# A change to a kernel

A Trainium2 kernel in raw Bass. Each change is traced through the code before it is run; then its result is given, and at the end why.

## The inputs

From the reference program:

~~~python
D_MODEL = 1024
BATCH = 1
SEQ = 1024
DEPTH = 1
DEC_BATCH = 8
DEC_SEQ = 8
PAST_LEN = 4096
PAGE_SIZE = 128
HEAD_DIM = 64
DILATED_GROUPS = ((128, 1), (512, 4), (2048, 16))
N_GROUPS = 3
H_A = 4
H_B = 4
D_A = N_GROUPS * H_A * HEAD_DIM
D_A_OUT = H_A * HEAD_DIM
D_B = H_B * HEAD_DIM
D_FF = 2816
CONV_W = 3
ROPE_THETA = 10000.0
EPS = 1e-6
Q_BLOCK = 128
SB_BIAS_INIT = -8.0
D_IN = 3 * D_A + 3 * D_B + 2 * D_MODEL
SPLITS = (D_A, 2 * D_A, 3 * D_A, 3 * D_A + D_B, 3 * D_A + 2 * D_B, 3 * D_A + 3 * D_B)
kernel_name = "hybrid_dilated_stickbreak_decoder_step"
_drawn_inputs = setup_inputs
def setup_inputs(seed: int = 0) -> dict:
    key = jax.random.key(seed)
    ks = jax.random.split(key, 24)
    f32 = jnp.float32
    def nrm(k, shape, scale):
        return jax.random.normal(k, shape, f32) * scale
    n_pages = PAST_LEN // PAGE_SIZE
    n_used = DEC_BATCH * n_pages
    n_pool = n_used + max(1, n_used // 4)
    perm = jax.random.permutation(ks[0], n_pool)
    page_table = perm[:n_used].reshape(DEC_BATCH, n_pages).astype(jnp.int32)
    win = [min(w, PAST_LEN) for (w, _) in DILATED_GROUPS]
    return {
        "x_prompt": nrm(ks[1], (BATCH, SEQ, D_MODEL), 1.0),
        "x_sample": nrm(ks[2], (DEC_BATCH, DEC_SEQ, D_MODEL), 1.0),
        "cache_kva1": nrm(ks[3], (DEPTH, DEC_BATCH, win[0], 2, H_A, HEAD_DIM), 1.0),
        "cache_kva2": nrm(ks[4], (DEPTH, DEC_BATCH, win[1], 2, H_A, HEAD_DIM), 1.0),
        "cache_kva3": nrm(ks[5], (DEPTH, DEC_BATCH, win[2], 2, H_A, HEAD_DIM), 1.0),
        "cache_kvb": nrm(ks[6], (DEPTH, n_pool, PAGE_SIZE, 2, H_B, HEAD_DIM), 1.0),
        "cache_conv": nrm(ks[7], (DEPTH, DEC_BATCH, CONV_W - 1, 2 * D_FF), 1.0),
        "page_table": page_table,
        "norm1_g": 1.0 + nrm(ks[8], (DEPTH, D_MODEL), 0.02),
        "w_in": nrm(ks[9], (DEPTH, D_MODEL, D_IN), D_MODEL ** -0.5),
        "b_gate": nrm(ks[10], (DEPTH, 2 * D_MODEL), 0.02),
        "w_proj_a": nrm(ks[11], (DEPTH, D_A_OUT, D_MODEL), D_A_OUT ** -0.5),
        "w_proj_b": nrm(ks[12], (DEPTH, D_B, D_MODEL), D_B ** -0.5),
        "w_o": nrm(ks[13], (DEPTH, D_MODEL, D_MODEL), D_MODEL ** -0.5),
        "norm2_g": 1.0 + nrm(ks[14], (DEPTH, D_MODEL), 0.02),
        "w_up": nrm(ks[15], (DEPTH, D_MODEL, 2 * D_FF), D_MODEL ** -0.5),
        "conv_w": nrm(ks[16], (DEPTH, CONV_W, 2 * D_FF), CONV_W ** -0.5),
        "conv_b": nrm(ks[17], (DEPTH, 2 * D_FF), 0.02),
        "w_down": nrm(ks[18], (DEPTH, D_FF, D_MODEL), D_FF ** -0.5),
        "sb_bias": SB_BIAS_INIT + nrm(ks[20], (DEPTH, H_B), 0.1),
        "norm_f_g": 1.0 + nrm(ks[19], (D_MODEL,), 0.02),
    }
def setup_inputs(seed=0):
    import zlib
    import numpy as np
    out = dict(_drawn_inputs(seed))
    spreads = {}
    factors = {'cache_kvb': 25.984,
     'norm1_g': 2.986,
     'b_gate': 8.0,
     'w_proj_b': 26.384,
     'norm2_g': 2.781,
     'conv_b': 3.682,
     'sb_bias': 64.0,
     'norm_f_g': 8.059}
    for name, (base, spread) in spreads.items():
        noise = np.random.default_rng([zlib.crc32(name.encode()), seed]).standard_normal(out[name].shape)
        drawn = base * np.exp(spread * noise) if base else spread * noise
        out[name] = __import__('jax').numpy.asarray(drawn.astype(out[name].dtype))
    for name, factor in factors.items():
        out[name] = (out[name] * factor).astype(out[name].dtype)
    return out
~~~

## The kernel

This version passes the check below. Parts that the changes do not touch are left out, as marked.

~~~python
from contextlib import ExitStack, contextmanager
import concourse.bass as bass
import numpy as np
from concourse import mybir
F32 = mybir.dt.float32
F32R = mybir.dt.float32r
I32 = mybir.dt.int32
ALU = mybir.AluOpType
ACT = mybir.ActivationFunctionType
AX = mybir.AxisListType
ds = bass.ds
P = 128
D = 1024
KD = D // P
SEQ = 1024
QT = SEQ // P
NB = 8
NS = 8
SROWS = NB * NS
ROWS = SEQ + SROWS
RT = QT + 1
HD = 64
PAST = 4096
PAGE = 128
PAGES = PAST // PAGE
# ... lines 26 to 29 left out
WCH = 512
# ... lines 31 to 33 left out
SLOTS = 4
Z_MAX = 41.0
SCALE = HD ** -0.5
# ... lines 37 to 41 left out
ROWCHUNKS = ((0, CHUNK), (CHUNK, 2 * CHUNK), (2 * CHUNK, ROWS))
FRONT = 2 * CHUNK
def past_wait(eng, K):
    eng.sem_inc(K["passed"], 1)
def rows_of(t):
    return SROWS if isinstance(t, int) and t == QT else P
def tile_rows(t):
    return ds(t * P, rows_of(t))
# ... lines 50 to 56 stand in the diff
    cos, sin = np.cos(ang), np.sin(ang)
    cos = np.concatenate([cos, cos], 1).astype(np.float32).reshape(RT, P, HD).transpose(1, 0, 2)
    sin = np.concatenate([-sin, sin], 1).astype(np.float32).reshape(RT, P, HD).transpose(1, 0, 2)
    a = np.arange(P)
    query, key = a[:, None], a[None, :]
    mask = np.where(np.stack([key >= query, key <= query, (key <= query) & (key // 64 == query // 64)], 1), 0.0, BIG).astype(np.float32)
    q = np.arange(P) % NS
    group, column = a // (4 * NS), a % (4 * NS)
    dec = np.full((P, 4 * P), BIG, np.float32)
# ... lines 66 to 70 left out
    for g, dil in enumerate(DILATIONS):
        delta = q[:, None] - np.arange(NS)[None, :]
        c0 = 3 * P + 4 * NS + NS * g
        dec[:, c0:c0 + NS] = np.where((delta >= 0) & (delta % dil == 0) & (group[:, None] == 0), 0.0, dec[:, c0:c0 + NS])
    later = (a[:, None] >= a[None, :]).astype(np.float32)
    strict = np.where(a[:, None] < a[None, :], 0.0, BIG).astype(np.float32)
    strict01 = (a[:, None] < a[None, :]).astype(np.float32)
    b, j = np.arange(SROWS)[:, None] // NS, np.arange(SROWS)[:, None] % NS
    col = np.arange(NB * 4 * NS)[None, :]
    own = np.zeros((P, NB * 4 * NS), np.float32)
    own[:SROWS] = (b == col // (4 * NS)) & (j < col % NS)
    same = column[:, None] == column[None, :]
    after = (same & (group[:, None] > group[None, :])).astype(np.float32)
    fold = (column[:, None] == np.arange(4 * NS)[None, :]).astype(np.float32)
    c = np.ascontiguousarray
    return {
        "ident": np.eye(P, dtype=np.float32), "later": later, "ones": np.ones((P, P), np.float32),
        "own01": own, "own": np.where(own > 0, 0.0, BIG).astype(np.float32),
        "strict": strict, "strict01": strict01,
        "cos": c(cos).reshape(P, RT * HD), "sin": c(sin).reshape(P, RT * HD),
        "maskp": mask.reshape(P, 3 * P), "maskd": dec, "after": after, "every": same.astype(np.float32), "fold": fold,
    }
class Store:
    def __init__(self, nc, ctx, stage):
        self.nc, self.ctx, self.stage, self.sems = nc, ctx, stage, []
    def sb(self, name, shape, dt=F32):
        return self.ctx.enter_context(self.nc.sbuf_tensor(f"{self.stage}_{name}", shape, dt))
    def psum(self, name, cols):
        return self.ctx.enter_context(self.nc.psum_tensor(f"{self.stage}_{name}", [P, cols], F32))
    def sem(self, name):
        self.sems.append(self.nc.alloc_semaphore(f"{self.stage}_{name}"))
        return self.sems[-1]
# ... lines 103 to 109 left out
def front_stage(nc, K, a, o, hT_hi, hT_lo, zs, gs, copied):
    with stage(nc, "fr") as s:
        w_in, b_gate = a["w_in"], a["b_gate"]
        XS = 3
        work = s.sb("work", [P, (XS + 2) * D])
        xt = work[:, 0:XS * D].rearrange("p (u d) -> p u d", u=XS)
        xn = work[:, XS * D:(XS + 2) * D].rearrange("p (u d) -> p u d", u=2)
        gt = work[:, 0:2 * ROWS].rearrange("p (u r) -> p u r", u=2)
        gain = s.sb("gain", [P, D])
        ss, var, std, r, t1, t2, rstd = (s.sb(n, [P, RT]) for n in ("ss", "var", "std", "r", "t1", "t2", "rstd"))
        cos_t, sin_t = s.sb("cos", [P, RT * HD]), s.sb("sin", [P, RT * HD])
        raw = s.sb("raw", [P, 2, KD, WCH])
        w_hi, w_lo = s.sb("w_hi", [P, 2, KD, WCH], F32R), s.sb("w_lo", [P, 2, KD, WCH], F32R)
# ... lines 123 to 128 stand in the diff
        gbank = [ps[:, 0:1536], ps[:, 1536:3072]]
        x_in, gain_in, rope_in, bg_in = [s.sem(f"x_in{i}") for i in range(XS)], s.sem("gain_in"), s.sem("rope_in"), s.sem("bg_in")
        first_in, raw_in = [s.sem(f"first_in{i}") for i in range(4)], [s.sem(f"raw_in{i}") for i in range(2)]
# ... lines 132 to 137 stand in the diff
        g_stored = [s.sem(f"g_stored{i}") for i in range(2)]
        PLAIN, ROPED, NG = 3, 3, 2 * D // WCH
        NZ = PLAIN + ROPED
# ... lines 141 to 146 stand in the diff
            def load_x(t):
                n = rows_of(t)
                if t >= XS:
                    sp.wait_ge(xn_ready, t - XS + 1)
                sp.dma_start(xt[0:n, t % XS, :], a["x"][t * P:t * P + n, :]).then_inc(x_in[t % XS], 16)
            load_x(0)
            sp.dma_start(gain[:, :], a["norm1_g"].partition_broadcast(P)).then_inc(gain_in, 16)
            load_x(1)
            load_x(2)
            sp.dma_start(cos_t[:, :], a["cos"]).then_inc(rope_in, 16)
            sp.dma_start(sin_t[:, :], a["sin"]).then_inc(rope_in, 16)
            load_x(3)
# ... lines 159 to 177 stand in the diff
        def _(pool):
            for i in range(4):
                pool.dma_start(raw[:, 0, 2 * i:2 * i + 2, :], w_view[:, 2 * i:2 * i + 2, column[0]:column[0] + WCH]).then_inc(first_in[i], 16)
            pool.dma_start(bg[:, :], b_gate).then_inc(bg_in, 16)
# ... lines 182 to 187 stand in the diff
        def _(act):
            def square(t):
                n = rows_of(t)
                act.wait_ge(x_in[t % XS], 16 * (t // XS + 1))
                if t >= 2:
                    act.wait_ge(tp_ready, t - 1)
                act.activation(xn[0:n, t % 2, :], xt[0:n, t % XS, :], ACT.Square, accum_out=ss[0:n, t:t + 1]).then_inc(ss_ready, 1)
            def root(t):
                act.wait_ge(var_ready, t + 1)
                act.activation(std[:, t:t + 1], var[:, t:t + 1], ACT.Sqrt).then_inc(std_ready, 1)
# ... lines 198 to 203 stand in the diff
            def first_head(i):
                act.wait_ge(first_in[i], 16)
                act.activation(w_hi[:, 0, 2 * i:2 * i + 2, :], raw[:, 0, 2 * i:2 * i + 2, :], ACT.Copy).then_inc(hi_done, 1)
            def head(p):
# ... lines 208 to 218 stand in the diff
            root(0)
            first_head(0)
            square(1)
            first_head(1)
            root(1)
            h_head(0)
            first_head(2)
# ... lines 226 to 229 left out
            for t in range(RT):
                if t + 3 < RT:
                    square(t + 3)
                if t + 2 < RT:
                    h_head(t + 2)
                if t + 3 < RT:
                    root(t + 3)
                copy(0, t)
# ... lines 238 to 247 stand in the diff
            act.wait_ge(bg_in, 16)
            for c in range(NG):
                for j in range(4):
                    g = c * 4 + j
                    act.wait_ge(g_ready, g + 1)
                    if g >= 2:
                        act.wait_ge(g_stored[g % 2], 16 * (g // 2))
                    act.activation(pieces(gt[:, g % 2, 0:FRONT]), front(gbank[g % 2]), ACT.Sigmoid,
                                   bias=bg[:, g:g + 1]).then_inc(g_done, 1)
                    act.activation(gt[:, g % 2, FRONT:ROWS], back(gbank[g % 2]), ACT.Sigmoid,
                                   bias=bg[:, g:g + 1]).then_inc(g_done, 1)
                if NZ + c + 2 < NCH:
                    head(NZ + c + 2)
        @block.vector
        def _(dve):
            def variance(t):
                dve.wait_ge(ss_ready, t + 1)
                dve.tensor_scalar(var[:, t:t + 1], ss[:, t:t + 1], 1.0 / D, EPS, ALU.mult, ALU.add).then_inc(var_ready, 1)
            def inverse(t):
# ... lines 267 to 274 left out
                dve.tensor_scalar(t1[:, c], t2[:, c], -0.5, 1.5, ALU.mult, ALU.add).then_inc(chain, 1)
# ... lines 276 to 278 left out
            def scale(t):
                n = rows_of(t)
# ... lines 281 to 284 left out
            def h_rest(t):
                n, u = rows_of(t), t % 2
                dve.wait_ge(h_hi_done, t + 1)
                dve.tensor_tensor(hT_lo[:, :, t * P:t * P + n],
                                  tp[:, u * D:(u + 1) * D].rearrange("p (k r) -> p k r", k=KD)[:, :, 0:n],
                                  hT_hi[:, :, t * P:t * P + n].bitcast(F32), ALU.subtract).then_inc(h_lo_done, 1)
            def first_rest(i):
                dve.wait_ge(hi_done, i + 1)
                dve.tensor_tensor(w_lo[:, 0, 2 * i:2 * i + 2, :], raw[:, 0, 2 * i:2 * i + 2, :],
                                  w_hi[:, 0, 2 * i:2 * i + 2, :].bitcast(F32), ALU.subtract).then_inc(lo_done, 1)
            def rest(p):
# ... lines 296 to 317 stand in the diff
            inverse(0)
            scale(0)
            variance(1)
            first_rest(0)
            first_rest(1)
            h_rest(0)
            inverse(1)
# ... lines 325 to 332 left out
                variance(t)
                h_rest(t - 1)
                inverse(t)
                scale(t)
            h_rest(RT - 1)
            rest(1)
            rest(2)
# ... lines 340 to 348 stand in the diff
        def _(pe):
            def turn(t):
                n, u = rows_of(t), t % 2
                pe.wait_ge(xn_ready, t + 1)
                if t >= 2:
                    pe.wait_ge(h_lo_done, t - 1)
                for k in range(KD):
                    last = pe.transpose(tp[:, u * D + k * P:u * D + k * P + n], xn[0:n, u, k * P:(k + 1) * P],
# ... lines 357 to 363 stand in the diff
                    pe.wait_ge(h_lo_done, t + 1)
                if i >= 3 and i - 3 < PLAIN * RT:
# ... lines 366 to 377 stand in the diff
            turn(0)
            turn(1)
            for t in range(RT):
                project(0, t)
                if t + 2 < RT:
                    turn(t + 2)
            for p in range(1, NZ):
                for t in range(RT):
                    project(p, t)
            pe.wait_ge(rope_parts, 3 * ROPED * RT)
            for g in range(4 * NG):
                c, j = NZ + g // 4, g % 4
# ... lines 390 to 393 left out
                transposed_product(pe, gbank[g % 2], [
                    (w[:, c % 2, k, j * P:(j + 1) * P], h[:, k, :])
                    for k in range(KD) for w, h in three_passes(w_hi, w_lo, hT_hi, hT_lo)]).then_inc(g_ready, 1)
# ... lines 397 to 403 left out
def back(banks, a=FRONT, b=ROWS):
# ... lines 405 to 412 left out
def copy_new_rows(eng, o, zs, copied):
    n = 0
    for g, w in enumerate(WINDOWS):
        w = min(w, SEQ)
        for part, c0 in enumerate((KA + 256 * g, VA + 256 * g)):
            cols = slice(part * 256, part * 256 + 256)
            eng.dma_start(o[f"p{g + 1}"][:, cols], zs[SEQ - w:SEQ, c0:c0 + 256]).then_inc(copied, 16)
            eng.dma_start(o[f"s{g + 1}"][:, WINDOWS[g] - NS:WINDOWS[g], cols],
                          zs[SEQ:ROWS, c0:c0 + 256].rearrange("(b i) c -> b i c", i=NS)).then_inc(copied, 16)
            n += 2
    eng.dma_start(o["pb"], zs[0:SEQ, KB:ZC]).then_inc(copied, 16)
    eng.dma_start(o["sb"], zs[SEQ:ROWS, KB:ZC]).then_inc(copied, 16)
    eng.wait_ge(copied, 16 * (n + 2))
def class_tiles(rows, g, part):
# ... lines 427 to 431 left out
    by_class = rows.rearrange("(i t r) c -> r i t c", t=QT, r=2)
    return [((slice(64 * part, 64 * part + 64), slice(0, QT)), by_class[part])]
def prompt_dilated_stage(nc, K, a, o, zs, ls, oTd):
    with stage(nc, "pd") as s:
        qrow, krow = s.sb("qrow", [P, 2, QT, 256]), s.sb("krow", [P, 2, QT, 256])
        vrow = s.sb("vrow", [P, 3, QT, 256])
        qk = s.sb("qk", [P, 3, QT, 4, P])
        mask = s.sb("mask", [P, 3 * P])
        UNITS = [(g, t) for g in range(3) for t in range(QT)]
# ... lines 441 to 445 left out
        oT = s.sb("oT", [P, 2, SEQ])
        mx, nm, den, lden, lse, share = (s.sb(n, [P, 2, 3, QT, 2]) for n in ("mx", "nm", "den", "lden", "lse", "share"))
        every = s.sb("every", [P, 2, 3, QT, 3, 2])
        top, total, least = s.sb("top", [P, 3 * QT, 2]), s.sb("total", [P, 3 * QT, 2]), s.sb("least", [P, 3 * QT, 2])
        sbank, tbank, obank = s.psum("sbank", 2048), s.psum("tbank", 1024), s.psum("obank", 1024)
        q_in, k_in = [s.sem(f"q_in{i}") for i in range(4)], [s.sem(f"k_in{i}") for i in range(4)]
        v_in = [s.sem(f"v_in{i}") for i in range(2)]
        mask_in, turned, moved, s_ready, s_done, nm_done, exp_done, scaled = (s.sem(n) for n in (
            "mask_in", "turned", "moved", "s_ready", "s_done", "nm_done", "exp_done", "scaled"))
        lden_done, lse_done, chain, tops_done, powers_done, share_done = (s.sem(n) for n in (
            "lden_done", "lse_done", "chain", "tops_done", "powers_done", "share_done"))
        ls_stored, every_in = [s.sem(f"ls_stored{i}") for i in range(2)], [s.sem(f"every_in{i}") for i in range(2)]
        v_done, o_done, o_stored, copied = (s.sem(n) for n in ("v_done", "o_done", "o_stored", "copied"))
# ... lines 459 to 463 left out
        def load_rows(eng, dst, c0, row_in):
            for i, (g, part) in enumerate(LOADS):
                if g == 2:
                    eng.wait_ge(turned, QT)
                rows = zs[0:SEQ, c0 + g * 256:c0 + g * 256 + 256]
# ... lines 469 to 471 left out
        def load_values(eng, groups, landed):
            for g in groups:
                for p in range(2):
                    for (ps, ts), src in class_tiles(zs[0:SEQ, VA + g * 256:VA + g * 256 + 256], g, p):
                        eng.dma_start(vrow[ps, g, ts, :], src).then_inc(landed, 16)
        @block.sync
        def _(sp):
# ... lines 479 to 492 left out
            for hp in range(2):
                sp.wait_ge(o_done, 2 * hp + 2)
                sp.dma_start(oTd[:, hp, 0:SEQ], oT[:, hp, :]).then_inc(o_stored, 16)
# ... lines 496 to 504 left out
        def _(act):
            act.preload_act_table_set(EXP_LN)
            def move(e, dst, n):
                act.wait_ge(turned, e + 1)
                act.activation(dst, tbank[:, e % 2 * 512:e % 2 * 512 + n], ACT.Copy).then_inc(moved, 1)
# ... lines 510 to 544 left out
        def _(dve):
# ... lines 546 to 563 left out
            def shares(hp):
# ... lines 565 to 571 left out
                dve.tensor_tensor(x, x, top[:, :, :].unsqueeze(2).to_broadcast([P, 3 * QT, 3, 2]), ALU.subtract).then_inc(tops_done, 1)
                dve.wait_ge(powers_done, hp + 1)
                dve.tensor_tensor(total[:, :, :], x[:, :, 0, :], x[:, :, 1, :], ALU.add).then_inc(chain, 1)
                dve.wait_ge(chain, c + 3)
                dve.tensor_tensor(total[:, :, :], total[:, :, :], x[:, :, 2, :], ALU.add).then_inc(chain, 1)
# ... lines 577 to 609 left out
        def _(pe):
# ... lines 611 to 641 left out
            def values(n):
# ... lines 643 to 651 left out
                for j, kt in enumerate(keys):
                    for h in range(2):
# ... lines 654 to 656 left out
                        if g == 0:
                            last = pe.matmul(obank[part, t * P:t * P + P], v, p, start=(t % 4 == 0 and j == 0), stop=False,
                                             skip_group_check=True)
                        elif g == 1:
                            r, half = t // 2, t % 2
# ... lines 662 to 682 left out
def prompt_stick_stage(nc, K, G, a, zs, oTd, extra_pool):
    with stage(nc, "ps") as s:
# ... lines 685 to 691 left out
        zbank, tbank, obank = s.psum("zbank", 2048), s.psum("tbank", 1024), s.psum("obank", 1024)
        row_in = [s.sem(f"row_in{t}") for t in range(QT)]
        small_in, bias_done, turned, moved, o_ready, o_done, o_stored = (s.sem(n) for n in (
            "small_in", "bias_done", "turned", "moved", "o_ready", "o_done", "o_stored"))
        z_ready, z_done, odds_done, soft_done, scanned, left_done, a_done = (s.sem(n) for n in (
# ... lines 697 to 719 left out
        def _(sp):
            sp.dma_start(strict[:, :], a["strict"]).then_inc(small_in, 16)
            sp.dma_start(bias[:, :], a["sb_bias"].partition_broadcast(P)).then_inc(small_in, 16)
            for t in range(QT):
                sp.dma_start(rows[:, t, :], zs[t * P:t * P + P, QB:ZC]).then_inc(row_in[t], 16)
            sp.dma_start(G["table"][:, :], a["page_table"]).then_inc(G["table_in"], 16)
            sp.wait_ge(row_in[QT - 1], 16)
# ... lines 727 to 729 left out
            sp.dma_start(oTd[:, 2:4, 0:SEQ], oT[:, :, :]).then_inc(o_stored, 16)
# ... lines 731 to 739 left out
        def _(act):
            act.preload_act_table_set(EXP_LN)
            act.wait_ge(small_in, 32)
            def move_rows(t):
                e = t_at["rows", t]
                act.wait_ge(turned, e + 1)
                act.activation(qk[:, t, :, :].rearrange("p j c -> p (j c)"), tbank[:, e % 2 * 512:e % 2 * 512 + 512],
                               ACT.Copy).then_inc(moved, 1)
            def move_weights(p, w):
                e, n = t_at[p, w], 2 * P * turned_blocks(p, w)
                act.wait_ge(turned, e + 1)
                act.activation(aT[:, e % 3, 0:n], tbank[:, e % 2 * 512:e % 2 * 512 + n], ACT.Copy).then_inc(moved, 1)
# ... lines 752 to 781 left out
        def _(dve):
# ... lines 783 to 785 left out
            def exponents(p):
# ... lines 787 to 789 left out
                for w in range(waves[p]):
                    c, i = wave_cols(p, w), w_at[p] + w
                    dve.wait_ge(z_ready, i + 1)
# ... lines 793 to 797 left out
            def scan(n):
# ... lines 799 to 802 left out
                dve.tensor_tensor_scan(out=suffix[:, n % 4, 0:L][:, ::-1], data0=soft[:, n % 4, 0:L][:, ::-1],
                                       data1=K["ones"][:, 0:1].to_broadcast([P, L]), initial=0.0,
                                       op0=ALU.add, op1=ALU.mult).then_inc(scanned, 1)
# ... lines 806 to 825 left out
        def _(pe):
# ... lines 827 to 835 left out
            def scores(p):
                qt, hp = PAIRS[p]
                pe.wait_ge(moved, t_at["rows", qt] + 1)
                for w in range(waves[p]):
# ... lines 840 to 851 left out
                    last.then_inc(z_ready, 1)
# ... lines 853 to 863 left out
            def values(p, w):
# ... lines 865 to 868 left out
                for j in range(turned_blocks(p, w)):
                    kt = 2 * w + j
                    for h in range(2):
                        part, v = slice(h * HD, h * HD + HD), 512 + (2 * hp + h) * HD
                        last = pe.matmul(obank[part, p % 2 * 512:p % 2 * 512 + P], rows[:, kt, v:v + HD],
                                         aT[:, e % 3, (2 * j + h) * P:(2 * j + h) * P + P], start=(kt == 0), stop=(kt == qt),
                                         skip_group_check=True)
# ... lines 876 to 889 left out
def load_pages(eng, G, a, groups, first, last, consumed=None):
    for k in range(first, last):
        u, half = k % SLOTS, k % 2 * (PAGES // 2)
# ... lines 893 to 895 left out
        for g in groups:
# ... lines 897 to 902 left out
            else:
# ... lines 904 to 908 left out
                eng.dma_start(pages[:, half + 4 * g:half + 4 * g + (4 if g < 3 else 1), :], src).then_inc(G["page_in"][u][g], 16)
def sample_stage(nc, K, G, a, zs, oTd):
    with stage(nc, "sm") as s:
        C = 4 * NS
# ... lines 913 to 917 left out
        after, same = s.sb("after", [P, P]), s.sb("same", [P, P])
# ... lines 919 to 935 left out
        tbank, zbank, obank = s.psum("tbank", 1024), s.psum("zbank", 1024), s.psum("obank", 512)
        abank, xbank, ybank = s.psum("abank", 512), s.psum("xbank", 512), s.psum("ybank", 512)
        rows_in, small_in, own_in, vnew_in = (s.sem(n) for n in ("rows_in", "small_in", "own_in", "vnew_in"))
        rows_turned, zeroed, padded, chain_a, chain_d, new_z_ready, sum_ready, bias_done = (s.sem(n) for n in (
            "rows_turned", "zeroed", "padded", "chain_a", "chain_d", "new_z_ready", "sum_ready", "bias_done"))
        spread_done, total_ready, total_done = (s.sem(n) for n in ("spread_done", "total_ready", "total_done"))
        turned, moved = s.sem("turned"), [s.sem("act_moved"), s.sem("dve_moved")]
        z_ready, z_done, odds_done, soft_done, scanned, left_done, a_done = (s.sem(n) for n in (
            "z_ready", "z_done", "odds_done", "soft_done", "scanned", "left_done", "a_done"))
        carry_ready, nbias_done, factor_done, a_turned, a_moved, v_done = (s.sem(n) for n in (
            "carry_ready", "nbias_done", "factor_done", "a_turned", "a_moved", "v_done"))
        nm_done, mx_turned, top_found, top_done, top_spread, peak_done, share_done, least_done = (s.sem(n) for n in (
            "nm_done", "mx_turned", "top_found", "top_done", "top_spread", "peak_done", "share_done", "least_done"))
        near_done, o_done, x_ready, x_done, o_stored = (s.sem(n) for n in ("near_done", "o_done", "x_ready", "x_done", "o_stored"))
# ... lines 950 to 960 left out
        def _(sp):
            sp.dma_start(rows[:, 0:ZC], zs[SEQ:ROWS, :]).then_inc(rows_in, 16)
            sp.dma_start(bias[:, :], a["stick_bias"]).then_inc(small_in, 16)
            sp.dma_start(bias4[:, :], a["sb_bias"].partition_broadcast(P)).then_inc(own_in, 16)
            sp.dma_start(own[:, :], a["own"][0:SROWS, :]).then_inc(own_in, 16)
            sp.dma_start(own01[:, :], a["own01"][0:SROWS, :]).then_inc(own_in, 16)
            sp.dma_start(new_v[:, :], zs[SEQ:ROWS, VB:VB + 256]).then_inc(own_in, 16)
# ... lines 968 to 971 left out
            for g in range(3):
                sp.dma_start(vnew[C + g * NS:C + (g + 1) * NS, :, :],
                             zs[SEQ:ROWS, VA + g * 256:VA + g * 256 + 256].rearrange("(b i) c -> i b c", i=NS)).then_inc(vnew_in, 16)
            load_pages(sp, G, a, (0, 1), 2, STEPS, v_done)
            sp.wait_ge(x_done, 4 * 2 * NB)
            sp.dma_start(oTd[:, 2:4, SEQ:ROWS], oT[:, :, :]).then_inc(o_stored, 16)
            sp.dma_start(oTd[:, 0:2, SEQ:ROWS], oT_a[:, :, :]).then_inc(o_stored, 16)
# ... lines 979 to 983 left out
        def move(eng, k, e):
# ... lines 985 to 987 left out
            if k:
                eng.wait_ge(z_ready, k)
            dst, src = kt[:, u, e // 2, 0:n], tbank[:, u * 512:u * 512 + n]
            if u == 0:
                eng.activation(dst, src, ACT.Copy).then_inc(moved[0], 1)
# ... lines 993 to 1047 left out
        def _(dve):
            dve.memset(qpad[:, :, :, :], 0.0).then_inc(zeroed, 1)
            dve.wait_ge(own_in, 64)
            dve.tensor_copy(bias_c[:, :].rearrange("p (h i) -> p h i", i=NS),
                            bias4[:, :].unsqueeze(2).to_broadcast([P, 4, NS])).then_inc(bias_done, 1)
            dve.wait_ge(zeroed, 1)
            dve.wait_ge(rows_turned, 2)
            for j in range(8):
                for h in range(2):
                    part, c = slice(h * HD, h * HD + HD), (2 * (j % 2) + h) * NS
                    dve.tensor_copy(qpad[part, j, :, c:c + NS],
                                    tbank[part, j * SROWS:(j + 1) * SROWS].rearrange("p (b i) -> p b i", i=NS)).then_inc(padded, 1)
# ... lines 1060 to 1062 left out
            dve.scalar_tensor_tensor(out=new_z[:, :].rearrange("p (b c) -> p b c", b=NB),
                                     in0=zbank[0:SROWS, 0:wide].rearrange("p (b c) -> p b c", b=NB), scalar=SCALE,
                                     in1=bias_c[0:SROWS, :].unsqueeze(1).to_broadcast([SROWS, NB, C]),
                                     op0=ALU.mult, op1=ALU.add).then_inc(chain_d, 1)
            dve.wait_ge(chain_a, 3)
            dve.scalar_tensor_tensor(out=new_ex[:, :], in0=new_z[:, :], scalar=0.0, in1=new_ex[:, :],
                                     op0=ALU.max, op1=ALU.add).then_inc(chain_d, 1)
# ... lines 1070 to 1072 left out
            dve.tensor_tensor(new_z[:, :], new_z[:, :], abank[0:SROWS, 0:wide], ALU.subtract).then_inc(chain_d, 1)
            dve.wait_ge(chain_d, 4)
            dve.tensor_tensor(new_z[:, :], new_z[:, :], own[:, :], ALU.add).then_inc(chain_d, 1)
            dve.tensor_copy(spread[:, :, :, :], new_sp[:, :, :].unsqueeze(2).to_broadcast([SROWS, NB, 4, C])).then_inc(spread_done, 1)
# ... lines 1077 to 1083 left out
            def exponents(k):
                u = k % 2
                dve.wait_ge(z_ready, k + 1)
                if k >= 2:
                    dve.wait_ge(a_turned, k - 1)
                dve.tensor_scalar(odds[:, u, :], zbank[:, u * 512:u * 512 + 512], bias_z[:, :], Z_MAX / SCALE,
                                  ALU.add, ALU.min).then_inc(z_done, 1)
            def suffix_sums(k):
# ... lines 1092 to 1096 left out
                dve.tensor_tensor_scan(out=suffix[:, v, ::-1], data0=soft[:, v, ::-1],
                                       data1=K["ones"][:, 0:1].to_broadcast([P, 512]), initial=0.0,
                                       op0=ALU.add, op1=ALU.mult).then_inc(scanned, 1)
# ... lines 1100 to 1110 left out
            def maxima(k):
                u, b = k % 2, k // 3
                w = b % 2
                dve.wait_ge(z_ready, k + 1)
# ... lines 1115 to 1119 left out
                dve.tensor_tensor_reduce(out=odds[:, u, :], in0=zbank[:, u * 512:u * 512 + 512], in1=mask[:, :], scale=1.0,
                                         scalar=-3e38, op0=ALU.add, op1=ALU.max, accum_out=mx[:, w:w + 1]).then_inc(z_done, 1)
                dve.wait_ge(z_done, k + 1)
                dve.tensor_scalar(nm[:, w:w + 1], mx[:, w:w + 1], -SCALE, None, ALU.mult).then_inc(nm_done, 1)
            def tops(k):
# ... lines 1125 to 1130 left out
                dve.tensor_copy(tops4[:, b % 2, :, :], top[:, :].unsqueeze(1).to_broadcast([1, 4, C])).then_inc(top_done, 1)
# ... lines 1132 to 1207 left out
        def _(pe):
# ... lines 1209 to 1242 left out
            def scores(k):
# ... lines 1244 to 1253 left out
                else:
# ... lines 1255 to 1265 left out
                    for g in range(3):
                        for hp in range(2):
                            c = z0 + 3 * P + C + g * NS
                            last = pe.matmul(zbank[0:C, c:c + NS], qpad[:, 2 * g + hp, b, :],
                                             new_kT[:, 2 * g + hp, b * NS:b * NS + NS], start=(hp == 0), stop=(hp == 1),
                                             tile_position=(0, 0), skip_group_check=True)
                last.then_inc(z_ready, 1)
# ... lines 1273 to 1303 left out
            def values(k):
# ... lines 1305 to 1308 left out
                def add(g, w, v, first, final, row=0):
                    return pe.matmul(obank[C * g:C * g + C, 0:256], w, v, start=first, stop=final,
                                     tile_position=(row, C * g), skip_group_check=True)
# ... lines 1312 to 1369 left out
def tail_stage(nc, K, a, o, gs, oTd):
    with stage(nc, "tl") as s:
        PAIRS = FT // 2
        TAPS = 11
        HC = D // 2
# ... lines 1375 to 1399 left out
        raw = s.sb("raw", [P, 2 * D])
        cw, cb = s.sb("cw", [P, 3, 2 * FT]), s.sb("cb", [P, 2 * FT])
        before = s.sb("before", [P, 2 * FT, 2 * NB])
# ... lines 1403 to 1409 left out
        zbank = [ps[:, b * 512:b * 512 + 512] for b in (2, 3, 0, 1)]
        tp = ps[:, 2048:4096]
        ups, dps = ps[:, 0:3072], ps[:, 3072:4096]
        small_in, gain_in, gain_f_in = s.sem("small_in"), s.sem("gain_in"), s.sem("gain_f_in")
        wp_in, o_in, g_in = [s.sem(f"wp_in{i}") for i in range(2)], [s.sem(f"o_in{i}") for i in range(4)], [s.sem(f"g_in{i}") for i in range(2)]
        wp_hi_done, wp_lo_done, o_hi_done, o_lo_done, m_ready, gated, summed, m_hi_done, m_lo_done = (s.sem(n) for n in (
            "wp_hi_done", "wp_lo_done", "o_hi_done", "o_lo_done", "m_ready", "gated", "summed", "m_hi_done", "m_lo_done"))
        wo_in, x_in = [s.sem(f"wo_in{i}") for i in range(2)], [s.sem(f"x_in{i}") for i in range(3)]
        wo_hi_done, wo_lo_done, z_ready, x_added = (s.sem(n) for n in ("wo_hi_done", "wo_lo_done", "z_ready", "x_added"))
        ss_init, ss_ready, var_ready, std_ready, chain, xn_ready, tp_ready, h_hi_done, h_lo_done = (s.sem(n) for n in (
            "ss_init", "ss_ready", "var_ready", "std_ready", "chain", "xn_ready", "tp_ready", "h_hi_done", "h_lo_done"))
        up_in, dn_in = s.sem("up_in"), s.sem("dn_in")
        up_hi_done, up_lo_done, dn_hi_done, dn_lo_done = (s.sem(n) for n in ("up_hi_done", "up_lo_done", "dn_hi_done", "dn_lo_done"))
        u_ready, scaled, tap, conv_done, gelu_done, f_done, f_hi_done, f_lo_done, d_ready, added, out_stored = (s.sem(n) for n in (
            "u_ready", "scaled", "tap", "conv_done", "gelu_done", "f_done", "f_hi_done", "f_lo_done", "d_ready", "added", "out_stored"))
        y_done, y_stored = s.sem("y_done"), [s.sem(f"y_stored{i}") for i in range(YS)]
# ... lines 1426 to 1429 left out
        def _(sp):
# ... lines 1431 to 1433 left out
            def load_wo(q):
# ... lines 1435 to 1439 left out
                sp.dma_start(raw_o[:, q % 2, :, :],
                             a["w_o"][k * P:(k + 2) * P, j * HC:j * HC + HC].rearrange("(k p) c -> p k c", p=P)).then_inc(wo_in[q % 2], 16)
# ... lines 1442 to 1474 left out
            sp.wait_ge(m_ready, 2 * KD)
# ... lines 1476 to 1479 left out
            sp.dma_start(x2[0:SROWS, QT, :], a["x"][SEQ:ROWS, :]).then_inc(x_in[2], 16)
            sp.wait_ge(m_lo_done, KD)
# ... lines 1482 to 1512 left out
        def _(act):
            def head_o(k):
                act.wait_ge(o_in[k], 16)
                act.activation(o_hi[:, k, :], oT[:, k, :], ACT.Copy).then_inc(o_hi_done, 1)
            def head_wp(q):
                act.wait_ge(wp_in[q % 2], 16 * (q // 2 + 1))
                act.activation(wp_hi[:, q, :], raw2[:, q % 2, :], ACT.Copy).then_inc(wp_hi_done, 1)
            def head_wo(q):
                act.wait_ge(wo_in[q % 2], 16 * (q // 2 + 1))
                k = q % 4 * 2
                act.activation(wo_hi[q // 4][:, k:k + 2, :], raw_o[:, q % 2, :, :], ACT.Copy).then_inc(wo_hi_done, 1)
# ... lines 1524 to 1532 left out
            def h_head(t):
                n, u = rows_of(t), t % 2
                act.wait_ge(tp_ready, t + 1)
                act.activation(T_hi[:, :, t * P:t * P + n],
                               tp[:, u * D:(u + 1) * D].rearrange("p (k r) -> p k r", k=KD)[:, :, 0:n],
                               ACT.Copy).then_inc(h_hi_done, 1)
            def head_up(j, u):
# ... lines 1540 to 1542 left out
                act.activation(up_hi[:, u, :, :], up_raw, ACT.Copy).then_inc(up_hi_done, 1)
            def head_down(i, u):
# ... lines 1545 to 1547 left out
                act.activation(dn_hi[:, u, :], dn_raw[:, :], ACT.Copy).then_inc(dn_hi_done, 1)
# ... lines 1549 to 1560 left out
            def head_f(i, u):
# ... lines 1562 to 1564 left out
                act.activation(f_hi[:, u, :], c[:, 1, :], ACT.Copy).then_inc(f_hi_done, 1)
# ... lines 1566 to 1588 left out
            for ct in range(KD):
                act.wait_ge(summed, ct + 1)
                act.activation(T_hi[:, ct, :], part[:, 0, :], ACT.Copy).then_inc(m_hi_done, 1)
                if 1 <= ct < 5:
                    head_wo(ct - 1)
            act.wait_ge(m_ready, 2 * KD)
# ... lines 1595 to 1597 left out
            for t in range(RT):
# ... lines 1599 to 1602 left out
                if t in (1, 4):
                    act.wait_ge(z_ready, RT)
# ... lines 1605 to 1622 left out
        def _(dve):
# ... lines 1624 to 1634 left out
            def add_x(j, t):
# ... lines 1636 to 1638 left out
                dve.wait_ge(z_ready, i + 1)
                x = x2[0:n, t, j * HC:j * HC + HC]
                dve.tensor_tensor(x, x, zbank[i % 4][0:n, :], ALU.add).then_inc(x_added, 1)
# ... lines 1642 to 1714 left out
            def add(i):
# ... lines 1716 to 1798 left out
        def _(pe):
# ... lines 1800 to 1828 left out
            def first_up(n):
                c0, c1 = ROWCHUNKS[n]
# ... lines 1831 to 1890 left out
def program(nc, a, o, scratch):
    zs, gs, oTd = scratch["zs"], scratch["gs"], scratch["oTd"]
# ... lines 1893 to 1921 left out
def kernel(**inputs):
# ... lines 1923 to 1955 left out
    scratch = {"zs": nc.dram_tensor("zs", (ROWS, ZC), F32, kind="Internal").ap(),
               "gs": nc.dram_tensor("gs", (2 * D // P, P, ROWS), F32, kind="Internal").ap(),
               "ls": nc.dram_tensor("ls", (2, SEQ, 6), F32, kind="Internal").ap(),
               "oTd": nc.dram_tensor("oTd", (P, 4, ROWS), F32, kind="Internal").ap()}
# ... lines 1960 to 1971 left out
~~~

## The check

Each version is built for the chip and then run in the instruction-level simulator with its race detector on. The run must end, and the outputs must be finite and agree with the reference within bounds. A version can fail by a data race, a semaphore race, a deadlock, NaN or inf, wrong values, a read of memory that it has not written, or a refusal by the build. The simulator fills memory that was never written with NaN and refuses most reads of bytes that still belong to an earlier tile.

## Change 1, to the kernel above

~~~diff
--- before.py
+++ after.py
@@ -50,7 +50,7 @@
 def three_passes(hi_a, lo_a, hi_b, lo_b):
     return ((hi_a, hi_b), (hi_a, lo_b), (lo_a, hi_b))
 def shape_constants():
-    pos = np.concatenate([np.arange(SEQ), np.tile(PAST + np.arange(NS), NB), np.zeros(P - SROWS)]).astype(np.float32)
+    pos = np.concatenate([np.arange(SEQ), *[np.tile(PAST + np.arange(NS), NB)] * 2]).astype(np.float32)
     half = HD // 2
     inv = (np.float32(10000.0) ** (-np.arange(half, dtype=np.float32) / np.float32(half))).astype(np.float32)
     ang = (pos[:, None] * inv[None, :]).astype(np.float32).astype(np.float64)
@@ -123,6 +123,7 @@
         zt = s.sb("zt", [P, 3, WCH])
         ra, rb = s.sb("ra", [P, WCH]), s.sb("rb", [P, WCH])
         bg = s.sb("bg", [P, 2 * D // P])
+        h_new = s.sb("h_new", [P, KD, SROWS])
         ps = s.psum("ps", 4096)
         tp = ps[:, 0:2 * D]
         zbank = [ps[:, (7 - j) * 512:(8 - j) * 512] for j in range(3)]
@@ -132,6 +133,7 @@
         ss_init, ss_ready, var_ready, std_ready, chain, xn_ready, tp_ready, h_hi_done, h_lo_done = (s.sem(n) for n in (
             "ss_init", "ss_ready", "var_ready", "std_ready", "chain", "xn_ready", "tp_ready", "h_hi_done", "h_lo_done"))
         hi_done, lo_done = s.sem("hi_done"), s.sem("lo_done")
+        new_done = s.sem("new_done")
         z_ready, rope_parts, rope_done, copy_done = (s.sem(n) for n in ("z_ready", "rope_parts", "rope_done", "copy_done"))
         z_stored = [s.sem(f"z_stored{i}") for i in range(3)]
         g_ready, g_done = s.sem("g_ready"), s.sem("g_done")
@@ -141,6 +143,9 @@
         NCH = NZ + NG
         column = [(ROPED + p) * WCH for p in range(PLAIN)] + [p * WCH for p in range(ROPED)] + [(NZ + p) * WCH for p in range(NG)]
         w_view = w_in.rearrange("(k p) n -> p k n", p=P)
+        HC = WCH // 2
+        def stored(p, t):
+            return (64 if t % 3 == QT % 3 else 48) * p + 16 * (t // 3)
         block = s.ctx.enter_context(nc.Block())
         @block.sync
         def _(sp):
@@ -159,19 +164,22 @@
             load_x(4)
             for p in range(NZ):
                 for t in range(RT):
-                    n = rows_of(t)
                     if p == 0 and t + 5 < RT:
                         load_x(t + 5)
                     if p < PLAIN:
                         sp.wait_ge(copy_done, p * RT + t + 1)
                     else:
                         sp.wait_ge(rope_done, (p - PLAIN) * RT + t + 1)
-                    sp.dma_start(zs[t * P:t * P + n, column[p]:column[p] + WCH], zt[0:n, t % 3, :]).then_inc(z_stored[t % 3], 16)
+                    if t < QT:
+                        sp.dma_start(zs[t * P:t * P + P, column[p]:column[p] + WCH], zt[:, t % 3, :]).then_inc(z_stored[t % 3], 16)
+                    for h in range(2 if t == QT else 0):
+                        c0 = column[p] + h * HC
+                        sp.dma_start(zs[SEQ:ROWS, c0:c0 + HC], zt[h * SROWS:(h + 1) * SROWS, t % 3, 0:HC]).then_inc(z_stored[t % 3], 16)
             for g in range(4 * NG):
                 sp.wait_ge(g_done, 2 * g + 2)
                 sp.dma_start(gs[g], gt[:, g % 2, :]).then_inc(g_stored[g % 2], 16)
             for i in range(3):
-                sp.wait_ge(z_stored[i], 16 * 3 * NZ)
+                sp.wait_ge(z_stored[i], stored(NZ, i))
             for i in range(2):
                 sp.wait_ge(g_stored[i], 16 * (D // P))
         @block.gpsimd
@@ -182,6 +190,8 @@
             pool.dma_start(raw[:, 1, :, :], w_view[:, :, column[1]:column[1] + WCH]).then_inc(raw_in[1], 16)
             for p in range(2, NCH):
                 pool.wait_ge(lo_done, 4 + p - 2)
+                if p - 2 < NZ:
+                    pool.wait_ge(z_ready, (p - 1) * RT)
                 pool.dma_start(raw[:, p % 2, :, :], w_view[:, :, column[p]:column[p] + WCH]).then_inc(raw_in[p % 2], 16)
                 pool.dma_start(o["s3"][p - 2, 0:WINDOWS[2] - NS, :], a["cache3"][p - 2, NS:WINDOWS[2], :]).then_inc(copied, 16)
         @block.scalar
@@ -198,6 +208,9 @@
             def h_head(t):
                 n, u = rows_of(t), t % 2
                 act.wait_ge(tp_ready, t + 1)
+                if t == QT:
+                    act.activation(h_new[:, :, :], tp[:, u * D:(u + 1) * D].rearrange("p (k r) -> p k r", k=KD)[:, :, 0:n],
+                                   ACT.Copy).then_inc(new_done, 1)
                 act.activation(hT_hi[:, :, t * P:t * P + n],
                                tp[:, u * D:(u + 1) * D].rearrange("p (k r) -> p k r", k=KD)[:, :, 0:n],
                                ACT.Copy).then_inc(h_hi_done, 1)
@@ -208,11 +221,11 @@
                 act.wait_ge(raw_in[p % 2], 16 * ((p + 1) // 2 if p % 2 else p // 2))
                 act.activation(w_hi[:, p % 2, :, :], raw[:, p % 2, :, :], ACT.Copy).then_inc(hi_done, 1)
             def copy(p, t):
-                n = rows_of(t)
+                c = HC if t == QT else WCH
                 act.wait_ge(z_ready, p * RT + t + 1)
                 if p * 3 + t // 3:
-                    act.wait_ge(z_stored[t % 3], 16 * (p * 3 + t // 3))
-                act.activation(zt[0:n, t % 3, :], zbank[t % 3][0:n, :], ACT.Copy).then_inc(copy_done, 1)
+                    act.wait_ge(z_stored[t % 3], stored(p, t))
+                act.activation(zt[:, t % 3, 0:c], zbank[t % 3][:, 0:c], ACT.Copy).then_inc(copy_done, 1)
             act.preload_act_table_set(SQRT)
             act.wait_ge(ss_init, 1)
             square(0)
@@ -238,10 +251,10 @@
                 if t == 4:
                     head(1)
             for p in range(1, PLAIN):
-                act.wait_ge(z_ready, p * RT)
-                head(p + 1)
                 for t in range(RT):
                     copy(p, t)
+                    if t == 4:
+                        head(p + 1)
             for p in range(PLAIN, NZ + 1):
                 act.wait_ge(z_ready, p * RT)
                 head(p + 1)
@@ -296,22 +309,21 @@
                 dve.wait_ge(hi_done, p + 4)
                 dve.tensor_tensor(w_lo[:, p % 2, :, :], raw[:, p % 2, :, :], w_hi[:, p % 2, :, :].bitcast(F32),
                                   ALU.subtract).then_inc(lo_done, 1)
-            def heads(ap, n):
-                return ap[0:n].rearrange("p (h d) -> p h d", d=HD)
+            def heads(ap, c):
+                return ap[:, 0:c].rearrange("p (h d) -> p h d", d=HD)
             def rotate(p, t):
-                n, half, i = rows_of(t), HD // 2, (p - PLAIN) * RT + t
-                z = heads(zbank[t % 3], n)
-                cos = cos_t[0:n, t * HD:(t + 1) * HD].unsqueeze(1).to_broadcast([n, WCH // HD, HD])
-                sin = sin_t[0:n, t * HD:(t + 1) * HD].unsqueeze(1).to_broadcast([n, WCH // HD, HD])
+                half, i = HD // 2, (p - PLAIN) * RT + t
+                c = HC if t == QT else WCH
+                z, a0, b0 = heads(zbank[t % 3], c), heads(ra, c), heads(rb, c)
+                cos = cos_t[:, t * HD:(t + 1) * HD].unsqueeze(1).to_broadcast([P, c // HD, HD])
+                sin = sin_t[:, t * HD:(t + 1) * HD].unsqueeze(1).to_broadcast([P, c // HD, HD])
                 dve.wait_ge(z_ready, p * RT + t + 1)
-                dve.tensor_tensor(heads(ra[:, :], n), z, cos, ALU.mult).then_inc(rope_parts, 1)
-                dve.tensor_tensor(heads(rb[:, :], n)[:, :, 0:half], z[:, :, half:HD], sin[:, :, 0:half],
-                                  ALU.mult).then_inc(rope_parts, 1)
-                dve.tensor_tensor(heads(rb[:, :], n)[:, :, half:HD], z[:, :, 0:half], sin[:, :, half:HD],
-                                  ALU.mult).then_inc(rope_parts, 1)
-                dve.wait_ge(z_stored[t % 3], 16 * (p * 3 + t // 3))
+                dve.tensor_tensor(a0, z, cos, ALU.mult).then_inc(rope_parts, 1)
+                dve.tensor_tensor(b0[:, :, 0:half], z[:, :, half:HD], sin[:, :, 0:half], ALU.mult).then_inc(rope_parts, 1)
+                dve.tensor_tensor(b0[:, :, half:HD], z[:, :, 0:half], sin[:, :, half:HD], ALU.mult).then_inc(rope_parts, 1)
+                dve.wait_ge(z_stored[t % 3], stored(p, t))
                 dve.wait_ge(rope_parts, 3 * i + 3)
-                dve.tensor_tensor(zt[0:n, t % 3, :], ra[0:n, :], rb[0:n, :], ALU.add).then_inc(rope_done, 1)
+                dve.tensor_tensor(zt[:, t % 3, 0:c], ra[:, 0:c], rb[:, 0:c], ALU.add).then_inc(rope_done, 1)
                 dve.wait_ge(rope_done, i + 1)
             dve.memset(ss[:, :], 1.0).then_inc(ss_init, 1)
             variance(0)
@@ -340,9 +352,10 @@
             rest(3)
             dve.wait_ge(rope_in, 32)
             for p in range(PLAIN, NZ):
-                rest(p + 1)
                 for t in range(RT):
                     rotate(p, t)
+                    if t == 4:
+                        rest(p + 1)
             for p in range(NZ + 1, NCH):
                 rest(p)
         @block.tensor
@@ -357,7 +370,7 @@
                                         K["ident"][0:n, 0:n])
                 last.then_inc(tp_ready, 1)
             def project(p, t):
-                n, i = rows_of(t), p * RT + t
+                i = p * RT + t
                 if t == 0 and p:
                     pe.wait_ge(lo_done, 4 + p)
                 if p == 0:
@@ -366,12 +379,21 @@
                     pe.wait_ge(copy_done, i - 2)
                 elif i >= 3:
                     pe.wait_ge(rope_parts, 3 * (i - 2 - PLAIN * RT))
+                if t == QT:
+                    pe.wait_ge(new_done, 1)
+                    for k in range(KD):
+                        for j in range(2):
+                            last = pe.matmul(zbank[t % 3][j * SROWS:(j + 1) * SROWS, 0:HC], h_new[:, k, :],
+                                             raw[:, p % 2, k, j * HC:(j + 1) * HC], start=(k == 0), stop=(k == KD - 1),
+                                             tile_position=(0, j * SROWS), skip_group_check=True)
+                    last.then_inc(z_ready, 1)
+                    return
                 m = 0
                 for k in range(KD):
                     if i == 0 and k % 2 == 0:
                         pe.wait_ge(lo_done, k // 2 + 1)
                     for h, w in three_passes(hT_hi, hT_lo, w_hi, w_lo):
-                        last = pe.matmul(zbank[t % 3][0:n, :], h[:, k, t * P:t * P + n], w[:, p % 2, k, :],
+                        last = pe.matmul(zbank[t % 3], h[:, k, t * P:t * P + P], w[:, p % 2, k, :],
                                          start=(m == 0), stop=(m == 3 * KD - 1))
                         m += 1
                 last.then_inc(z_ready, 1)
~~~

### Trace

1. Hunks in order.
- `pos`: the last 64 entries become a second copy of the sample positions; touches `cos`, `sin`.
- New SBUF tile `h_new` [P, KD, 64], fp32.
- New semaphore `new_done`.
- `HC` = 256 and `stored(p, t)`.
- Sync stores: tile `QT` goes out as two DMAs from `zt[h*64:(h+1)*64, 2, 0:256]`; the final waits use `stored(NZ, i)`.
- Pool: added wait on `z_ready` before reloading `raw`.
- `h_head(QT)`: extra copy of `tp` into `h_new`.
- `copy`: all 128 partitions, `c` columns, `stored` count.
- ACT loop: `head(p + 1)` moves to after `copy(p, 4)`; the wait `z_ready >= p * RT` goes.
- `heads`, `rotate`: 128 partitions, `c` columns.
- DVE loop: `rest(p + 1)` moves to after `rotate(p, 4)`.
- `project`: `n` goes; new branch for `t == QT` reading `h_new` and `raw`, writing `zbank[2]`; the other tiles use the full bank.

2. Tables. `pos` has 1024 + 64 + 64 = 1152 = 9 × 128 entries, so the reshape holds. Partitions 64..127 of tile 8 now carry the positions of sample rows 0..63. In the new layout those partitions hold the same rows, columns 256..511. 256 columns are 4 whole heads, so the rotation halves stay within a head.

3. `z_stored` counts. QT = 8, 8 % 3 = 2. Per chunk, slot 0 gets t = 0, 3, 6 (48), slot 1 gets t = 1, 4, 7 (48), slot 2 gets t = 2, 5 and two DMAs at t = 8 (64). `stored(0, 8)` = 32, `stored(1, 2)` = 64, `stored(5, 8)` = 320 + 32 = 352. Final waits have `i // 3` = 0: 288, 288, 384, equal to the totals. Can a wait land between the two paired DMAs? The values for slot 2 are 64p, 64p + 16 and 64p + 32; 64p + 48 is never waited for. The next store on the slot follows a `copy` or `rotate` that waited for the full 64(p+1), so each count has one meaning.

4. Store mapping. The matmul for j writes partitions j·64.. with weight columns j·256..; the DMA for h reads partitions h·64.. into `column[p] + h * HC`. They match. `copy` at t = 8 reads `zbank[2][:, 0:256]`, all written by the two groups.

5. Accumulation. Both groups set `start=(k == 0)` in one bank. The Trainium skill, page "PSUM — Partial Sum Buffer", says a first matmul clears the written-bits only on the quadrants it writes, and that groups in different quadrants of a bank are independent. j = 0 covers quadrants 0 and 1, j = 1 covers 2 and 3. Both use row position 0, so these are column tiles; the same page allows column tiles to share a bank on disjoint partitions. The column position 64 equals the output's start partition. Operands are fp32 SBUF on both sides, K = 128, M = 64, N = 256.

6. `h_new`. ACT writes it after `act.wait_ge(tp_ready, 9)`; PE reads it after `pe.wait_ge(new_done, 1)`. Both copies read `tp[:, 0:1024]`, banks 0 and 1. DVE's `h_rest(8)` waits `h_hi_done >= 9`, raised by the second copy, which follows the first on ACT's in-order queue, so no bank is shared in time. `h_head(8)` is issued at loop trip t = 6 and needs `turn(8)`, which PE issues after `project(0, 6)`, before `project(0, 8)`: no cycle. The tile adds 8 × 64 × 4 = 2 KiB per partition; the stage total cannot be formed from the printed lines.

7. `raw` as a new PE operand. Write before read: PE waits `lo_done >= 4 + p` at t = 0, behind `rest(p)`, `head(p)` and `raw_in`. Overwrite: the load of chunk p replaces chunk p − 2, last read by `project(p - 2, 8)`, whose increment brings `z_ready` to (p − 2)·9 + 9 = (p − 1)·9. The added wait is exactly that: p = 2 waits 9, p = 7 waits 54, the total of 6 × 9. p = 8, 9 skip it, and gate chunks do not read `raw` on PE.

8. Does dropping `z_ready >= p * RT` expose `w_hi`? `head(p + 1)` overwrites the slot of chunk p − 1. It now follows `copy(p, 4)`, which waited `z_ready >= 9p + 5`, a stronger condition. `w_lo` follows through `hi_done`. The order of `hi_done` increments is unchanged: four first heads, then heads 1, 2, 3, 4.

9. Deadlock, plain chunks. `head(2)` follows `copy(1, 4)` and needs `raw_in[0] >= 16`. Pool p = 2 needs `lo_done >= 4` and `z_ready >= 9`, both met by then. `rest(2)` blocks DVE, but DVE has nothing that chunk 1 needs after `rest(1)`. ACT continues with `copy(1, 5..8)`, PE finishes chunk 1, then waits `lo_done >= 6` from `rest(2)`. `head(3)` after `copy(2, 4)` needs pool p = 3: `lo_done >= 5`, `z_ready >= 18`, met. `rest(3)` gives 7, releasing `project(3, 0)`.

10. Deadlock, roped chunks. ACT at p = 3 waits `z_ready >= 27`, then `head(4)` needs pool p = 4: `lo_done >= 6`, `z_ready >= 27`, met. DVE runs `rotate(3, 0..4)`, then `rest(4)` with `hi_done >= 8`, met. At p = 5: `head(6)` needs `z_ready >= 45` and pool p = 6 with `lo_done >= 8` and `z_ready >= 45`; `rest(6)` follows `rotate(5, 4)`. At p = 6 ACT waits 54, and pool p = 7 needs `lo_done >= 9`, `z_ready >= 54`. `z_ready` reaches 54 through `project(5, 8)`, needing only `rotate(5, 5)`; DVE's `rest(7)` comes after all rotates. Every wait is reachable. `rest(p + 1)` overwrites `w_lo` of chunk p − 1, finished before `head(p + 1)` raised `hi_done`.

11. Bank reuse. `project(p, 8)` keeps the waits on `copy_done >= i - 2` or `rope_parts`, placed before the new branch; for p = 0, t = 8 that is `copy_done >= 6`, covering `copy(0, 5)` on bank 5. The gate stage still waits `rope_parts >= 81`; lines 390 to 393 are left out. `rotate` at t = 8 reads and writes only columns 0..255 of `ra`, `rb`, `zt`, all written in that call, with the `rope_parts` and `rope_done` waits kept. `hT_hi` and `hT_lo` for tile 8 are still written for the gates.

12. Weighing. No race, miscount or cycle follows from the printed lines. The riskiest new access is PE reading `raw` while pool reloads it, closed by `pool.wait_ge(z_ready, (p - 1) * RT)`. The remaining doubts are the 2 KiB of SBUF, the fp32 column-tiled matmul at the build, and the accuracy of a plain fp32 product; none shows a fault on the page. The forecast is a pass.

Verdict before the run: it passes the check (chance of passing: 80 in 100).

### Result

The version passed the check. It also gave the right result on a Trainium2 chip.

## Why change 1 passed

A near version failed with a data race:

~~~text
PsumBankConflict: PSUM bank conflict (core 0): DVE READ(fr_ps) and the earlier Activation READ(fr_ps) both use PSUM bank 0, partitions 0-31, and nothing orders them: the earlier instruction is Activation instruction #39 and engine DVE is only synchronized with Activation instructions through #38.
Prior Instruction I-368 : ACT Activation out=[dt.float32@fr_h_new_set:[[512, 128], [1, 512]]] in=[dt.float32@fr_ps_set:[[4096, 128], [128, 8], [1, 64]], 0, 1, 0] func=ActivationFunctionType.Copy  update:S[fr_new_done]++1
[cut]
~~~

From that version to this one:

~~~diff
--- before.py
+++ after.py
@@ -209,10 +209,10 @@
                 n, u = rows_of(t), t % 2
                 act.wait_ge(tp_ready, t + 1)
+                if t == QT:
+                    act.activation(h_new[:, :, :], tp[:, u * D:(u + 1) * D].rearrange("p (k r) -> p k r", k=KD)[:, :, 0:n],
+                                   ACT.Copy).then_inc(new_done, 1)
                 act.activation(hT_hi[:, :, t * P:t * P + n],
                                tp[:, u * D:(u + 1) * D].rearrange("p (k r) -> p k r", k=KD)[:, :, 0:n],
                                ACT.Copy).then_inc(h_hi_done, 1)
-                if t == QT:
-                    act.activation(h_new[:, :, :], tp[:, u * D:(u + 1) * D].rearrange("p (k r) -> p k r", k=KD)[:, :, 0:n],
-                                   ACT.Copy).then_inc(new_done, 1)
             def first_head(i):
                 act.wait_ge(first_in[i], 16)
~~~

The tightest spot is the added ScalarE copy of `tp` into `h_new` in `h_head(QT)`. For t = 8, u = 0, so it reads `tp[:, 0:1024]`, PSUM banks 0 and 1. VectorE's `h_rest(8)` reads the same banks, and its only wait is `dve.wait_ge(h_hi_done, t + 1)`.

The deciding rule is in the Trainium skill, page "PSUM — Partial Sum Buffer": two engines on one bank and quadrant at once collide, reads against reads included. The message applies the same rule.

In this version the `h_new` copy stands before the `hT_hi` copy. ScalarE's queue is strict FIFO, so the instruction that raises `h_hi_done` is ScalarE's last reader of those banks for this tile, and the existing wait covers both copies.

The near version had the two copies the other way round. Its message names I-368, the copy into `fr_h_new` that updates `fr_new_done`, as Activation instruction #39, with DVE synchronized only through #38. In that version the `hT_hi` copy stands directly before it and raises `h_hi_done`. Of the printed VectorE reads of PSUM in this stage, `rotate` uses banks 5 to 7, and the only read of bank 0 after `turn(8)` is `h_rest(8)`. DVE never waits on `new_done`, so nothing ordered the later copy against that read on bank 0.

The original kernel had one ScalarE reader there, and it carried `h_hi_done` itself. This version was also right on a chip; no run of the near version on a chip is shown.

The trace in hindsight. Step 6 decided it: it saw both copies reading banks 0 and 1 and that `h_hi_done` is raised by the second. Step 7 is loose in one place: the wait `lo_done >= 4 + p` holds for p ≥ 1, and chunk 0 is covered by the waits `lo_done >= k // 2 + 1` in `project(0, 0)`. The counts in steps 3, 7, 9, 10 and 11 hold on recount (288, 288, 384; 9 and 54; 81).

Step 12 ranked the `raw` reload as the riskiest access, while the failing near version broke at the copy order of step 6.

Step 11 rested on left-out gate lines, step 9 partly on left-out VectorE lines, and step 6 could not form the SBUF total. The result settles the doubts of step 12: the 2 KiB fits, the fp32 column-tiled matmul builds, and its accuracy is within bounds.

To carry over. When a change adds a read of a PSUM bank that another engine reads next, check that the wait of the other engine covers the last instruction of the first engine to touch that bank. Two reads from different engines need ordering too.
